# A change to a kernel

A Trainium2 kernel in raw Bass. Each change is traced through the code before it is run; then its result is given, and at the end why.

## The inputs

From the reference program:

~~~python
D_MODEL = 1024
BATCH = 1
SEQ = 256
DEPTH = 2
N_EVEN = (DEPTH + 1) // 2
N_ODD = DEPTH // 2
D_FF = 2816
RMS_EPS = 1e-6
ROPE_THETA = 10000.0
GLA_HEADS = 4
GLA_DK = 64
GLA_DV = 128
GLA_GATE_RANK = 16
GLA_GATE_TAU = 16.0
GLA_CHUNK = 64
POOL_WINDOWS = (2, 4, 8, 16)
POOL_GROUPS = 4
POOL_GROUP_DIM = 128
POOL_DIM = POOL_GROUPS * POOL_GROUP_DIM
ATT_HEADS = 8
ATT_KV_HEADS = 2
ATT_HEAD_DIM = 128
IDX_HEADS = 4
IDX_DIM = 64
TOPK_MAX = 256
Q_BLOCK = 128
EVEN_SIZES = (GLA_HEADS * GLA_DK, GLA_HEADS * GLA_DK, GLA_HEADS * GLA_DV, GLA_HEADS * GLA_DV, GLA_GATE_RANK, POOL_DIM)
EVEN_IN = sum(EVEN_SIZES)
EVEN_SPLITS = tuple(int(s) for s in np.cumsum(EVEN_SIZES)[:-1])
EVEN_MIX = GLA_HEADS * GLA_DV + POOL_DIM
ODD_SIZES = (ATT_HEADS * ATT_HEAD_DIM, ATT_KV_HEADS * ATT_HEAD_DIM, ATT_KV_HEADS * ATT_HEAD_DIM, IDX_HEADS * IDX_DIM, IDX_DIM, IDX_HEADS)
ODD_IN = sum(ODD_SIZES)
ODD_SPLITS = tuple(int(s) for s in np.cumsum(ODD_SIZES)[:-1])
DEPTH_2 = 1
def setup_inputs(seed=0):
    out = dict(first_inputs(seed))
    for name, value in second_inputs(seed + 1).items():
        if name != "x":
            out[name + "_2"] = value
    return out
def setup_inputs(seed=0):
    import zlib
    import numpy as np
    out = dict(_drawn_inputs(seed))
    spreads = {}
    factors = {'ffn2_norm': 3.265,
     'gla_out_norm': 3.535,
     'pool_scale': 2.679,
     'ffn1_norm_2': 6.562,
     'mix_norm_2': 8.0,
     'mla_q_lat_norm_2': 8.0,
     'mla_kv_lat_norm_2': 8.0,
     'mla_q_nope_gain_2': 8.0,
     'mla_q_rope_gain_2': 8.0,
     'mla_k_nope_gain_2': 8.0,
     'mla_k_rope_gain_2': 8.0,
     'fox_q_gain_2': 8.0,
     'fox_k_gain_2': 8.0,
     'b_gate_2': 37.188,
     'ffn2_norm_2': 7.416}
    for name, (base, spread) in spreads.items():
        noise = np.random.default_rng([zlib.crc32(name.encode()), seed]).standard_normal(out[name].shape)
        drawn = base * np.exp(spread * noise) if base else spread * noise
        out[name] = __import__('jax').numpy.asarray(drawn.astype(out[name].dtype))
    for name, factor in factors.items():
        out[name] = (out[name] * factor).astype(out[name].dtype)
    return out
~~~

## The kernel

This version passes the check below. Parts that the changes do not touch are left out, as marked.

~~~python
from contextlib import ExitStack
import numpy as np
import concourse.bass as bass
from concourse import mybir
ALU = mybir.AluOpType
ACT = mybir.ActivationFunctionType
AX = mybir.AxisListType.X
F32 = mybir.dt.float32
F32R = mybir.dt.float32r
I32 = mybir.dt.int32
D = 1024
FF = 2816
EPS = 1e-6
RAW = 4
SPLIT = 3
# ... lines 16 to 21 stand in the diff
    ident = np.eye(128, dtype=np.float32)
    masks = [np.tile(np.eye(128, dtype=np.int32), (1, 2))]
    for s in LEVELS:
        i = t[(t // s) % 2 == 1]
        m = (t[:, None] // (2 * s) == i[None, :] // (2 * s)) & ((t[:, None] // s) % 2 == 0)
        masks.append(np.tile(m.astype(np.int32), (1, 2)))
    masks = np.ascontiguousarray(np.concatenate(masks, axis=1))
    windows = np.zeros((4, 256, 256), np.float32)
    for g, w in enumerate((2, 4, 8, 16)):
# ... lines 31 to 53 left out
        self.sem, self.step, self.count, self.at, self.known = sem, step, 0, {}, False
    def mark(self, *names):
        self.count += self.step
        for n in names:
            assert self.at.get(n) == (self.count if self.known else None), n
            self.at[n] = self.count
        return self.sem
# ... lines 61 to 69 left out
    def wait_ge(self, sem, value):
        if self.seen.get(sem.name, 0) < value:
            self.seen[sem.name] = value
            self.e.wait_ge(sem, value)
class Counting:
    def op(self, *args, **kwargs):
        return self
    matmul = transpose = copy = mul = activation = tensor_tensor = tensor_scalar = tensor_copy = op
    scalar_tensor_tensor = tensor_reduce = tensor_tensor_scan = copy_predicated = reciprocal = op
    max = match_replace = memset = dma_start = then_inc = wait_ge = op
class Turned:
    def __init__(self, hi, lo):
        self.hi, self.lo = hi, lo
class Job:
# ... lines 84 to 105 stand in the diff
        self.SG = sb(self.name + "SG", [128, 2, 2, 512])
        self.H = sb(self.name + "H", [128, 2, 2, 512])
        for d in self.d:
            d.act = self.hT
def full_blocks(K):
    return [(k, min(4, (K - k) // 128), 128) for k in range(0, K, 512)]
def both(job):
    return [(job, i) for i in range(len(job.blocks))]
# ... lines 114 to 118 left out
def program(nc, T, out):
    with ExitStack() as ctx:
        def sb(name, shape, dt=F32, c=ctx):
            return c.enter_context(nc.sbuf_tensor(name, shape, dt))
        def signal(name, step=1):
            return Signal(ctx.enter_context(nc.semaphore(name)), step)
# ... lines 125 to 131 stand in the diff
        s_gate = signal("s_gate", 16)
        s_pos = signal("s_pos", 16)
        s_out = signal("s_out", 16)
        s_hi = signal("s_hi")
        s_lo = signal("s_lo")
        s_mm = signal("s_mm")
        s_turn = signal("s_turn")
# ... lines 139 to 145 stand in the diff
        wlo = sb("wlo", [128, SPLIT, 2048], F32R)
        X = sb("X", [128, 2, D])
        XT = Turned(sb("xt_hi", [128, 8, 256], F32R), sb("xt_lo", [128, 8, 256], F32R))
        YT = Turned(sb("yt_hi", [128, 8, 256], F32R), sb("yt_lo", [128, 8, 256], F32R))
        ident = sb("ident", [128, 128])
        early = ctx.enter_context(ExitStack())
        G = sb("G", [128, 128])
        junk = sb("junk", [128, 512])
# ... lines 154 to 158 left out
        RS = sb("RS", [128, 2])
# ... lines 160 to 175 left out
        g_out = col_jobs("gla_out", T["even_w_out"][0], D, [(0, 512), (512, 512)], YT, ("yt", "gla"))
# ... lines 177 to 180 left out
        d_out = col_jobs("dsa_out", T["odd_w_out"][0], D, [(0, 512), (512, 512)], YT, ("yt", "dsa"))
# ... lines 182 to 189 left out
        c_out = col_jobs("c_out", T["w_o_2"][0], D, [(0, 512), (512, 512)], XT, ("xt", "mixed"))
        def together(a, b):
            return [(a, 0), (b, 0), (a, 1), (b, 1)]
        plan = (a1.order() + together(ga, gqk) + both(gu) + both(gv) + both(gg) + together(*g_out)
# ... lines 194 to 199 left out
        for v, (job, i) in enumerate(plan):
            job.at[i] = v
        def pieces(v):
            job, i = plan[v]
            nk, wd = job.blocks[i][1], job.width
            if v < 2 or isinstance(job.blocks[i][2], tuple):
                return [((j,), job.rows(i, j), slice(j * wd, (j + 1) * wd)) for j in range(nk)]
            return [(tuple(range(nk)), job.blocks[i][2], slice(0, nk * wd))]
        pair_of = {}
        class Pair:
            def __init__(self, name):
                i = pair_of[name]
                self.ap = ps[:, 2 * i:2 * i + 2, :]
                self.flat = self.ap.rearrange("p b n -> p (b n)")
        gcols, at = {}, 0
# ... lines 215 to 232 left out
        for name, src, n in gain_rows:
# ... lines 234 to 242 left out
        rows0 = sb("rows0", [8, 128], F32, early)
        rows = sb("rows", [128, 128], F32, early)
        G0 = sb("G0", [128, 8], F32, early)
# ... lines 246 to 333 left out
        with ExitStack() as sc:
            LAT = sb("m_lat", [128, 2, 360], F32, sc)
            SG = sb("m_sg", [128, 2, 2048], F32, sc)
# ... lines 337 to 370 left out
        def sync(e):
            q = Waits(e)
            def load(v):
                job, i = plan[v]
                k0, nk, nr = job.blocks[i]
                s = s_raw[v % RAW]
                if v >= RAW:
                    q.wait_ge(*s_lo[v - RAW, "all"])
                if isinstance(nr, tuple):
                    (c0, wd), = job.cols
                    for j, n in enumerate(nr):
                        e.dma_start(raw[0:n, v % RAW, j * wd:(j + 1) * wd], job.w[k0 + 128 * j:k0 + 128 * j + n, c0:c0 + wd]).then_inc(
                            s.mark((v, j), *([v] if j == len(nr) - 1 else [])), 16)
# ... lines 384 to 408 stand in the diff
                g = gcols[name]
# ... lines 410 to 416 stand in the diff
                    q.wait_ge(*s_dve["x", "c2", n, tt])
                    e.dma_start(out[0, 128 * tt:128 * tt + 128, 512 * n:512 * n + 512],
                                X[:, tt, 512 * n:512 * n + 512]).then_inc(s_out.mark((n, tt)), 16)
            q.wait_ge(*s_out[1, 1])
        def tensor(e):
            q = Waits(e)
            idle = [(0, ()), (1, ()), (2, ()), (3, ())]
            def take(name):
                i, emptied = idle.pop(0)
                for mark in emptied:
                    q.wait_ge(*mark)
                pair_of[name] = i
                return Pair(name)
            def give(name, *emptied):
                idle.append((pair_of[name], emptied))
            def steps(job, i, j0=0, j1=4):
                v = job.at[i]
                k0, nk, _ = job.blocks[i]
                pair = take(job.name) if i == 0 and j0 == 0 else Pair(job.name)
                wd, end = job.width, i == len(job.blocks) - 1
                order = [(j, tt) for j in range(j0, min(j1, nk)) for tt in range(2)]
                if v == len(plan) - 1:
                    order = [(j, tt) for tt in range(2) for j in range(nk)]
                for j, tt in order:
                    kt, n = k0 // 128 + j + job.k_off, job.rows(i, j)
                    q.wait_ge(*s_dve[job.key, kt])
                    q.wait_ge(*s_lo[v, j])
                    hi_w, lo_w = (w[0:n, v % SPLIT, j * wd:(j + 1) * wd] for w in (whi, wlo))
                    h, l = (a[0:n, kt, 128 * tt:128 * tt + 128] for a in (job.act.hi, job.act.lo))
                    o = pair.ap[:, tt, 0:wd]
                    e.matmul(o, h, hi_w, start=i == 0 and j == 0, stop=False)
                    e.matmul(o, h, lo_w, start=False, stop=False)
                    t = e.matmul(o, l, hi_w, start=False, stop=end and j == nk - 1)
                    if j == nk - 1:
                        t.then_inc(s_mm.mark((v, tt), *([(job.name, tt)] if end else [])), 1)
            def turn(name, sources, key, kt0):
                pair = take(name)
                for b, halves in enumerate(sources):
                    n = halves[0].shape[1]
                    for tt in range(2):
                        t = e.transpose(pair.flat[0:n, 256 * b + 128 * tt:256 * b + 128 * tt + 128], halves[tt], ident[:, :])
# ... lines 458 to 470 stand in the diff
                            t = e.transpose(pair.ap[:, tt, 128 * b:128 * b + 128], f.H[:, c % 2, tt, 128 * b:128 * b + 128], ident[:, :])
# ... lines 472 to 478 stand in the diff
                steps(u[0], 0)
                steps(g[0], 1)
                steps(u[0], 1)
                combined(0)
                for c in range(1, 6):
                    steps(g[c], 0)
                    flip(c - 1)
# ... lines 486 to 493 stand in the diff
                steps(d[0], 0, 0, 3)
                flip(5)
# ... lines 496 to 499 left out
                if f is c2:
                    steps(d[1], 0)
                elif f is b2:
# ... lines 503 to 511 left out
            def gain_turn():
                pair = take("gains")
                q.wait_ge(*s_rows["all"])
                e.transpose(pair.ap[:, 0, 0:n_rows], rows[0:n_rows, :], ident[0:n_rows, 0:n_rows]).then_inc(s_turn.mark("gains"), 1)
                give("gains", s_dve["gains"])
            def position_turn():
                pair = take("pos")
                q.wait_ge(*s_dve["pos_f"])
                e.transpose(pair.flat[:, 0:4], pos_f[:, :], ident[0:4, 0:4]).then_inc(s_turn.mark("pos"), 1)
# ... lines 521 to 561 left out
            def gla():
                def decays():
# ... lines 564 to 571 left out
                    q.wait_ge(*s_mix["gla"])
# ... lines 573 to 585 left out
                def diagonal():
# ... lines 587 to 589 left out
                    for r in range(2):
                        for hp in range(2):
                            for tt in range(2):
                                p, tk = slice(64 * r, 64 * r + 64), slice(128 * tt, 128 * tt + 128)
                                c0 = 512 * r + 256 * hp + 128 * tt
# ... lines 595 to 597 left out
                def level(lv):
# ... lines 599 to 601 left out
                    for r in range(2):
                        for hp in range(2):
                            p = slice(64 * r, 64 * r + 64)
                            c0 = 512 * r + 256 * hp
# ... lines 606 to 672 left out
                steps(g_out[0], 0)
                steps(g_out[1], 0, 0, 2)
                q.wait_ge(*s_dve["O"])
                turn("got", [[O[:, tt, 128 * h:128 * h + 128] for tt in range(2)] for h in range(4)], ("yt", "gla"), 0)
# ... lines 677 to 685 stand in the diff
                    a, b = take("iq"), take("ik")
                    q.wait_ge(*s_dve["index", 1])
                    for h in range(4):
                        for tt in range(2):
                            t = e.transpose(a.flat[0:64, 256 * h + 128 * tt:256 * h + 128 * tt + 128],
                                            Iq[:, tt, 64 * h:64 * h + 64], ident[:, :])
                    t.then_inc(s_turn.mark("iq"), 1)
                    for tt in range(2):
                        t = e.transpose(b.flat[0:64, 128 * tt:128 * tt + 128], Iq[:, tt, 256:320], ident[:, :])
# ... lines 695 to 697 left out
                def index_scores():
# ... lines 699 to 702 left out
                    t.then_inc(s_turn.mark(("is", 1)), 1)
                    for h in range(4):
                        t = e.matmul(p0.flat[:, 128 * h:128 * h + 128], QIT[:, h, 0:128], KIT[:, 0:128], start=True, stop=True)
                    t.then_inc(s_turn.mark(("is", 0)), 1)
# ... lines 707 to 717 left out
                def query_turn(n):
# ... lines 719 to 722 left out
                    for h in range(4):
                        for tt in range(2):
                            c0 = 512 * n + 128 * h
# ... lines 726 to 766 left out
                steps(d_out[0], 0)
                steps(d_out[1], 0, 0, 2)
                probabilities(dat, 1, 1)
                steps(d_out[1], 0, 2, 3)
                head_values(1)
# ... lines 772 to 780 stand in the diff
                    q.wait_ge(*s_act["lat"])
                    turn("latt", [[LAT[:, tt, c:c + n] for tt in range(2)] for c, n in ((0, 128), (128, 64), (192, 128))], ("yt", "lat"), 0)
                    pair = take("ft")
                    q.wait_ge(*s_dve["ft"])
                    for tt in range(2):
                        t = e.transpose(pair.ap[0:80, 1, 128 * tt:128 * tt + 128], FT[:, tt, :], ident[:, :])
                    t.then_inc(s_turn.mark("ft"), 1)
                    give("ft", s_dve["fz"])
                def head_turn(name, buf, at_, n, g):
                    pair = take(name)
                    for h in range(4):
                        for tt in range(2):
                            c0 = at_(4 * g + h)
# ... lines 794 to 902 left out
                steps(c_out[0], 0)
                steps(c_out[1], 0, 0, 2)
                mixed_turn(1)
# ... lines 906 to 924 stand in the diff
            ffn(b1)
            dsa()
            ffn(b2)
            ffn(c1)
            mla()
            ffn(c2)
        def scalar(e):
            q = Waits(e)
            at_unit = [0]
            def unit():
                v = at_unit[0]
                at_unit[0] += 1
                if v < len(plan):
                    for js, n, c in pieces(v):
                        high(v, js, n, c)
            def high(v, js, n, c):
                q.wait_ge(*(s_first[js[0]][0] if v == 0 else s_raw[v % RAW][v]))
                if v >= SPLIT:
                    q.wait_ge(*s_mm[v - SPLIT, 1])
                e.copy(whi[0:n, v % SPLIT, c], raw[0:n, v % RAW, c]).then_inc(s_hi.mark(*[(v, j) for j in js]), 1)
            def turned(name, act, kt0, gains, rows=(128,) * 4):
                pair = Pair(name)
                q.wait_ge(*s_turn[name])
                for b in range(0, len(rows), 2):
                    for i in range(b, min(b + 2, len(rows))):
                        n = rows[i]
                        t = e.mul(act.hi[0:n, kt0 + i, :], pair.flat[0:n, 256 * i:256 * i + 256], 1.0 if gains is None else gains(i)[0:n, :])
                    t.then_inc(s_act.mark((name, "hi", b)), 1)
            def turn_x(x, n):
# ... lines 954 to 960 stand in the diff
                    q.wait_ge(*s_act.now())
                    e.activation(junk[:, :], X[:, tt, 512 * n:512 * n + 512], ACT.Square,
                                 accum_out=ssq[:, tt, n:n + 1]).then_inc(s_act.mark(("sq", x, n, tt)), 1)
            def scaled(name, dst, job, rs, lo=0, hi=None):
                q.wait_ge(*s_mm[job.name, 1])
                pair = Pair(job.name)
                for tt in range(2):
                    t = e.mul(dst(tt), pair.ap[:, tt, lo:hi or job.width], rs[:, tt:tt + 1])
                t.then_inc(s_act.mark(name), 1)
# ... lines 970 to 976 stand in the diff
                    if c >= 2:
                        q.wait_ge(*s_dve["H", name, c - 2, 1])
                    for tt in range(2):
# ... lines 980 to 986 stand in the diff
                        e.copy(f.hT.hi[:, 4 * c:4 * c + nq, 128 * tt:128 * tt + 128],
                               pair.ap[:, tt, 0:128 * nq].rearrange("p (q t) -> p q t", q=nq)).then_inc(s_act.mark(("hh", name, c, tt)), 1)
                unit()
                turn_x(f.x, 1)
                unit()
                if f is a1:
# ... lines 993 to 995 left out
                if f is c1:
# ... lines 997 to 1000 left out
                for c in range(1, 6):
                    unit()
                    flip(c - 1)
# ... lines 1004 to 1011 stand in the diff
                for i in range(1, 6):
                    unit()
                if f is not c2:
                    squares(name, 0)
                unit()
                if f is not c2:
                    turn_x(name, 0)
# ... lines 1019 to 1037 left out
            def probabilities(at, g, before=None):
# ... lines 1039 to 1042 left out
                e.copy(at.P0[:, :, :], Pair((name, "p", g, 0)).flat.rearrange("p (h t) -> p h t", h=4)).then_inc(s_act.mark((name, "P0", g)), 1)
            def gla():
# ... lines 1045 to 1067 left out
                e.mul(gQT[:, :, :], Pair("qkt").flat[:, 0:512].rearrange("p (h t) -> p h t", h=2), 0.125).then_inc(s_act.mark("gqt"), 1)
# ... lines 1069 to 1076 left out
                e.copy(PT[:, :, :], Pair("pools").flat.rearrange("p (g t) -> p g t", g=4)).then_inc(s_act.mark("pt"), 1)
# ... lines 1078 to 1091 left out
                pair = Pair("go")
                for i in range(8):
# ... lines 1094 to 1096 left out
                    q.wait_ge(*s_act["gsq", i - 4] if i >= 4 else s_act["sq", "a1", 1, 1])
                    e.activation(junk[:, c], pair.ap[:, tt, c], ACT.Square, accum_out=s8[:, i:i + 1]).then_inc(s_act.mark(("gsq", i)), 1)
                unit()
# ... lines 1100 to 1108 stand in the diff
                    q.wait_ge(*s_turn["dqt", n])
                    e.copy(dQT[:, 4 * n:4 * n + 4, :], Pair(("dqt", n)).flat.rearrange("p (h t) -> p h t", h=4)).then_inc(s_act.mark(("dqt", n)), 1)
                unit()
                turn_x("b1", 1)
# ... lines 1113 to 1115 left out
                scaled("di", lambda tt: Iq[:, tt, :], di, RS)
# ... lines 1117 to 1120 left out
                e.copy(QIT[:, :, :], Pair("iq").flat[0:64, :].rearrange("p (h t) -> p h t", h=4)).then_inc(s_act.mark("qit"), 1)
                q.wait_ge(*s_turn["ik"])
                e.copy(KIT[:, :], Pair("ik").flat[0:64, 0:256]).then_inc(s_act.mark("kit"), 1)
                for tt, dst in ((1, R1), (0, R0)):
                    w = 128 * (tt + 1)
                    q.wait_ge(*s_turn["is", tt])
# ... lines 1127 to 1130 left out
                e.copy(dKT[:, :, :], Pair("dkt").flat[:, 0:512].rearrange("p (g t) -> p g t", g=2)).then_inc(s_act.mark("dkt"), 1)
# ... lines 1132 to 1139 left out
                scaled("dv", lambda tt: dV[:, tt, :], dv, RS)
# ... lines 1141 to 1143 left out
                softmax(dat, 1, 1)
                unit()
                unit()
# ... lines 1147 to 1155 stand in the diff
                    for i, x in enumerate(norm_views[name]):
                        n = x.shape[2]
                        dst = norm_room[i % 2][:, 0:8 * n].rearrange("p (h n) -> p h n", h=8)
# ... lines 1159 to 1169 left out
                def mla_turn(g):
                    q.wait_ge(*s_turn["m_", "s", ("f", 1), 0])
                    q.wait_ge(*s_turn["mq", g])
                    e.copy(mQT[:, 4 * g:4 * g + 4, :], Pair(("mq", g)).flat[0:96, :].rearrange("p (h t) -> p h t", h=4)).then_inc(s_act.mark(("mq", g)), 1)
# ... lines 1174 to 1229 left out
                e.copy(mKT[64:96, :, :], bc(Pair("krt").ap[64:96, 0, 0:256], 1, 8)).then_inc(s_act.mark("krt"), 1)
# ... lines 1231 to 1240 left out
                q.wait_ge(*s_dve["gate", 3])
                for i in (1, 0):
                    for tt in range(2):
                        t = e.activation(SG[:, tt, 1024 * i:1024 * i + 1024], SG[:, tt, 1024 * i:1024 * i + 1024], ACT.Sigmoid)
# ... lines 1245 to 1250 left out
                turned(("mixt", 0), XT, 0, None)
                unit()
# ... lines 1253 to 1269 stand in the diff
            ffn(a2)
            ffn(b1)
            dsa()
            ffn(b2)
            ffn(c1)
            mla()
            ffn(c2)
        def vector(e):
# ... lines 1278 to 1282 left out
            def unit():
                v = at_unit[0]
                at_unit[0] += 1
                if v < len(plan):
                    ps_ = pieces(v)
                    for p in ps_:
                        low(v, *p, done=p is ps_[-1])
            def low(v, js, n, c, done):
                q.wait_ge(*s_hi[v, js[0]])
                e.tensor_tensor(wlo[0:n, v % SPLIT, c], raw[0:n, v % RAW, c], whi[0:n, v % SPLIT, c].bitcast(F32),
                                ALU.subtract).then_inc(s_lo.mark(*[(v, j) for j in js], *([(v, "all")] if done else [])), 1)
            def turned(name, key, act, kt0, gains, rows=(128,) * 4):
                pair = Pair(name)
                for b in range(0, len(rows), 2):
                    q.wait_ge(*s_act[name, "hi", b])
                    for i in range(b, min(b + 2, len(rows))):
                        n = rows[i]
                        src, h, l = pair.flat[0:n, 256 * i:256 * i + 256], act.hi[0:n, kt0 + i, :], act.lo[0:n, kt0 + i, :]
# ... lines 1301 to 1305 left out
            def turn_x(x, n):
                turned(("xt", x, n), ("xt", x), XT, 4 * n, lambda i: gains_of[x](4 * n + i))
            def rsqrt(src, n, scales, dst, name):
                v, a, b, y = nv[:, 0:n], na[:, 0:n], nb[:, 0:n], ny[:, 0:n]
                q.wait_ge(*norm_done[0])
                for c, m, s in scales:
                    e.tensor_scalar(nv[:, c:c + m], src[:, c:c + m], s, EPS, ALU.mult, ALU.add).then_inc(s_dve.mark(), 1)
# ... lines 1313 to 1316 left out
                for c in (1.0, 1.0 / 4, 1.0 / 16):
# ... lines 1318 to 1322 left out
                    e.scalar_tensor_tensor(y, b, 3.0, y, ALU.subtract, ALU.mult).then_inc(s_dve.mark(), 1)
# ... lines 1324 to 1333 left out
            def add_to_x(version, n, job, scale, turned_x, squared):
                pair = Pair(job.name)
                q.wait_ge(*s_turn["xt", turned_x, n])
                q.wait_ge(*s_act["sq", squared, n, 1])
                for tt in range(2):
                    q.wait_ge(*s_mm[job.name, tt])
                    xs = X[:, tt, 512 * n:512 * n + 512]
                    e.scalar_tensor_tensor(xs, pair.ap[:, tt, :], scale, xs, ALU.mult, ALU.add).then_inc(s_dve.mark(("x", version, n, tt)), 1)
            def ffn(f, rs=None):
# ... lines 1343 to 1359 stand in the diff
                        hh, ll = (a[:, 4 * c:4 * c + nq, 128 * tt:128 * tt + 128] for a in (f.hT.hi, f.hT.lo))
                        src = pair.ap[:, tt, 0:128 * nq].rearrange("p (q t) -> p q t", q=nq)
                        names = [((name, "ht"), 4 * c + i) for i in range(nq)] if tt == 1 else []
                        e.tensor_tensor(ll, src, hh.bitcast(F32), ALU.subtract).then_inc(s_dve.mark(*names), 1)
                unit()
                turn_x(f.x, 1)
                unit()
                if f is a1:
                    row_scale("in", RS, ("rs", "in"))
# ... lines 1369 to 1371 left out
                if f is c1:
# ... lines 1373 to 1375 left out
                for c in range(1, 6):
                    unit()
                    flip(c - 1)
# ... lines 1379 to 1386 stand in the diff
                unit()
                flip(5)
# ... lines 1389 to 1392 left out
                if f is not c2:
                    turn_x(name, 0)
# ... lines 1395 to 1399 left out
            def second_scale():
                row_scale("b2", RF, "rf")
                q.wait_ge(*s_mix["fin"])
                for m in range(2):
                    q.wait_ge(*s_turn["xt", "b2", m])
# ... lines 1405 to 1409 left out
            def third_scale():
                row_scale("fin", RS, "rs_fin")
                after_mine()
                e.tensor_tensor(RS[:, :], RS[:, :], RF[:, :], ALU.mult).then_inc(s_dve.mark(("rs", "b2")), 1)
            def all_gains():
                q.wait_ge(*s_turn["gains"])
                e.tensor_copy(G[:, 0:n_rows], Pair("gains").ap[:, 0, 0:n_rows]).then_inc(s_dve.mark(), 1)
# ... lines 1417 to 1420 left out
            def rotation_tables():
                q.wait_ge(*s_pos["all"])
                e.tensor_copy(pos_f[:, :], pos_i[:, :]).then_inc(s_dve.mark("pos_f"), 1)
                q.wait_ge(*s_turn["pos"])
                e.tensor_copy(pos[:, :], Pair("pos").flat[:, 0:4]).then_inc(s_dve.mark("pos"), 1)
# ... lines 1426 to 1436 left out
                e.tensor_scalar(kk[:, :, :], kk[:, :, :], MAGIC, None, ALU.subtract).then_inc(s_dve.mark(), 1)
# ... lines 1438 to 1456 left out
            def rotate(x, heads, f0, step, f, spare, tt, name):
# ... lines 1458 to 1460 left out
                for dst, src, table in parts:
                    e.tensor_tensor(dst, src, table, ALU.mult).then_inc(s_dve.mark(), 1)
                after_mine()
                e.tensor_tensor(x, a, b, ALU.add).then_inc(s_dve.mark(name), 1)
            def logits(at, g, i, scale, over, before=None):
                name = at.name
                for tt in (1, 0):
# ... lines 1468 to 1472 left out
                    src = Pair((name, "s", g, tt)).flat[:, 0:4 * w].rearrange("p (h s) -> p h s", h=4)
                    e.scalar_tensor_tensor(L, src, scale, bc(over[:, tt, 0:w], 1, 4), ALU.mult, ALU.add).then_inc(s_dve.mark((name, "L", g, tt)), 1)
# ... lines 1475 to 1487 left out
            def probabilities(at, g, before=None):
# ... lines 1489 to 1492 left out
                e.tensor_copy(at.P1[:, :, :], Pair((name, "p", g, 1)).flat[:, 0:512].rearrange("p (h t) -> p h t", h=4)).then_inc(s_dve.mark((name, "P1", g)), 1)
            def gla():
                def level_in(lv):
# ... lines 1496 to 1502 left out
                    e.tensor_tensor(dv_, bv, bv[:, :, s - 1:s].broadcast_to([128, n, 2 * s]), ALU.subtract).then_inc(s_dve.mark(("df", lv)), 1)
                def place(lv):
                    src = Pair(("lv", lv)).flat.rearrange("p (h n) -> p h n", h=4)
                    q.wait_ge(*s_turn["lv", lv])
                    if lv == 8:
                        e.tensor_copy(STX[:, :, :], src[:, :, 0:128]).then_inc(s_dve.mark(("picked", 8)), 1)
                        return
                    m = bc(masks[:, 256 * lv if lv == 0 else 256 + 128 * (lv - 1):256 + 128 * lv], 1, 4)
                    if lv == 0:
                        q.wait_ge(*s_mix["gla"])
                        q.wait_ge(*s_pool["st"])
                        e.copy_predicated(ST[:, :, :, :].rearrange("p h a i -> p h (a i)"), m, src).then_inc(s_dve.mark(("picked", 0)), 1)
# ... lines 1515 to 1530 left out
                e.tensor_copy(ALT[:, :], Pair("alt").flat[0:16, 0:256]).then_inc(s_dve.mark("alt"), 1)
# ... lines 1532 to 1541 left out
                e.tensor_copy(gKT[:, :, :], Pair("qkt").flat[:, 512:1024].rearrange("p (h t) -> p h t", h=2)).then_inc(s_dve.mark("gkt"), 1)
# ... lines 1543 to 1568 left out
                for tt in range(2):
                    for h in range(4):
                        c = slice(128 * h, 128 * h + 128)
                        e.scalar_tensor_tensor(O[:, tt, c], Pair("go").ap[:, tt, c], r8[:, 4 * tt + h:4 * tt + h + 1], GA[:, tt, c],
                                               ALU.mult, ALU.mult).then_inc(s_dve.mark(*(["O"] if (tt, h) == (1, 3) else [])), 1)
                unit()
                unit()
# ... lines 1576 to 1583 stand in the diff
                held = {1: [I2[:, 1, 0:256], I3[:, 1, 0:256]], 0: [I2[:, 0, 0:128], I3[:, 0, 0:128]]}
                def select():
                    for _ in range(2):
# ... lines 1587 to 1615 left out
                q.wait_ge(*s_rows["all"])
# ... lines 1617 to 1639 left out
                turned(("d_", "v", 0), ("yt", "dsa"), YT, 0, None)
# ... lines 1641 to 1643 left out
                unit()
                unit()
                probabilities(dat, 1, 0)
# ... lines 1647 to 1654 stand in the diff
                def head_norm(name, on_pool):
                    views = norm_views[name]
                    for i, x in enumerate(views):
                        n = x.shape[2]
                        src = norm_room[i % 2][:, 0:8 * n].rearrange("p (h n) -> p h n", h=8)
                        q.wait_ge(*s_act["hnsq", name, i])
                        q.wait_ge(*norm_done[0])
                        e.tensor_reduce(s24[:, 8 * i:8 * i + 8], src, AX, ALU.add).then_inc(s_dve.mark(("hns", name, i)), 1)
# ... lines 1663 to 1672 left out
                def gate(i):
                    pair = Pair(gate2[i].name)
                    q.wait_ge(*s_mm[gate2[i].name, 1])
                    q.wait_ge(*s_gate["all"])
                    for tt in range(2):
                        x = SG[:, tt, 512 * i:512 * i + 512]
                        e.scalar_tensor_tensor(x, pair.ap[:, tt, :], RS[:, tt:tt + 1], x, ALU.mult, ALU.add).then_inc(
# ... lines 1680 to 1695 left out
                q.wait_ge(*s_gate["all"])
# ... lines 1697 to 1759 left out
                for n in range(2):
# ... lines 1761 to 1765 left out
                    for tt in range(2):
                        gs = SG[:, tt, 512 * n:512 * n + 512]
                        e.tensor_tensor(gs, Pair(bm[n].name).ap[:, tt, :], gs, ALU.mult).then_inc(s_dve.mark(*([("gated", n)] if tt else [])), 1)
                        after_mine()
                        e.tensor_tensor(mixed[n][:, tt, :], mixed[n][:, tt, :], gs, ALU.add).then_inc(s_dve.mark(*([("mixed", n)] if tt else [])), 1)
                unit()
                unit()
# ... lines 1773 to 1791 stand in the diff
            gla()
            ffn(a2)
            ffn(b1)
            dsa()
            ffn(b2)
            ffn(c1, "fin")
            mla()
            ffn(c2)
        def gpsimd(e):
# ... lines 1801 to 1803 left out
            def rotate(x, heads, f0, step, f, spare, tt, name):
# ... lines 1805 to 1808 left out
                for dst, src, table in parts:
                    e.tensor_tensor(dst, src, table, ALU.mult).then_inc(s_pool.mark(), 1)
# ... lines 1811 to 1816 left out
            def gla():
                phase_done(a1)
                e.dma_start(masks[:, :], T["c_masks"]).then_inc(s_mix.mark(), 16)
                e.dma_start(win0[:, :, :], T["c_win0"].rearrange("p (g t) -> p g t", g=4)).then_inc(s_mix.mark(), 16)
                e.dma_start(win1[:, :, :], T["c_win1"].rearrange("p (g t) -> p g t", g=4)).then_inc(s_mix.mark(), 16)
                e.dma_start(pw[:, :, :], T["pool_w"][0].rearrange("g c d -> c g d")).then_inc(s_mix.mark(), 16)
                e.dma_start(gw[:, :], T["gla_gate_w"][0]).then_inc(s_mix.mark("gla"), 16)
# ... lines 1824 to 1842 left out
            def dsa():
# ... lines 1844 to 1851 left out
            def mla():
                phase_done(c1)
                e.dma_start(fc[:, :], T["c_forget"]).then_inc(s_gate.mark(), 16)
                e.dma_start(rope_gain[:, 0, :], T["mla_q_rope_gain_2"][0].partition_broadcast(128)).then_inc(s_gate.mark(), 16)
                e.dma_start(rope_gain[:, 1, :], T["mla_k_rope_gain_2"][0].partition_broadcast(128)).then_inc(s_gate.mark(), 16)
                for tt in range(2):
                    e.dma_start(SG[:, tt, :], T["b_gate_2"][0].rearrange("a b -> (a b)").partition_broadcast(128)).then_inc(
# ... lines 1859 to 1874 left out
                q.wait_ge(*s_gate["all"])
# ... lines 1876 to 1890 left out
            e.dma_start(pos_i[0:2, :], T["positions"].rearrange("a (t p) -> (a t) p", p=128)).then_inc(s_pos.mark(), 16)
            e.dma_start(pos_i[2:4, :], T["positions_2"].rearrange("a (t p) -> (a t) p", p=128)).then_inc(s_pos.mark(), 16)
            e.dma_start(inv[:, :], T["c_inv"]).then_inc(s_pos.mark("all"), 16)
            gla()
            dsa()
            q.wait_ge(*s_mm[d_out[1].at[1], 1])
            q.wait_ge(*s_act["sq", "dsa", 1, 1])
            q.wait_ge(*s_dve["rs", "dsa"])
            e.dma_start(final_gain[:, :], T["final_norm"].partition_broadcast(128)).then_inc(s_mix.mark("fin"), 16)
# ... lines 1900 to 1906 left out
        def _(e):
            sync(e)
        @block.tensor
        def _(e):
            tensor(e)
        @block.vector
        def _(e):
            vector(e)
        @block.scalar
        def _(e):
            scalar(e)
        @block.gpsimd
        def _(e):
# ... lines 1920 to 1927 left out
def kernel(**inputs):
# ... lines 1929 to 1931 left out
    arrays, T = {}, {}
# ... lines 1933 to 1936 left out
    for name, a in arrays.items():
        T[name[3:]] = nc.dram_tensor(name, a.shape, mybir.dt.from_np(a.dtype), kind="ExternalInput").ap()
# ... lines 1939 to 1942 left out
~~~

## The check

Each version is built for the chip and then run in the instruction-level simulator with its race detector on. The run must end, and the outputs must be finite and agree with the reference within bounds. A version can fail by a data race, a semaphore race, a deadlock, NaN or inf, wrong values, a read of memory that it has not written, or a refusal by the build. The simulator fills memory that was never written with NaN and refuses most reads of bytes that still belong to an earlier tile.

## Change 1, to the kernel above

~~~diff
--- before.py
+++ after.py
@@ -16,6 +16,7 @@
 HIDE = -1.0e30
 OUTSIDE = -1.0e38
 PICKED = -3.0e38
+WARM = 4
 LEVELS = [1, 2, 4, 8, 16, 32, 64]
 def constants():
     t = np.arange(128)
@@ -84,22 +85,26 @@
     def __init__(self, name, w, blocks, cols, act, key, k_off=0):
         self.name, self.w, self.blocks, self.cols = name, w, blocks, cols
         self.act, self.key, self.k_off, self.at = act, key, k_off, {}
-        self.width = sum(n for _, n in cols)
+        self.width = sum(c[1] for c in cols)
     def rows(self, i, j):
         rows = self.blocks[i][2]
         return rows[j] if isinstance(rows, tuple) else rows
 class Ffn:
     def __init__(self, name, x, gate, g0, up, u0, down, XT):
         self.name, self.x = name, x
-        chunks = [(c, min(512, FF - c)) for c in range(0, FF, 512)]
-        self.g = [Job(f"{name}g{i}", gate, full_blocks(D), [(g0 + c, n)], XT, ("xt", x)) for i, (c, n) in enumerate(chunks)]
-        self.u = [Job(f"{name}u{i}", up, full_blocks(D), [(u0 + c, n)], XT, ("xt", x)) for i, (c, n) in enumerate(chunks)]
+        self.widths = [512] * 5 + [256]
+        self.g = [Job(f"{name}g{i}", gate, full_blocks(D), [(g0 + 512 * i, 512)], XT, ("xt", x)) for i in range(5)]
+        self.u = [Job(f"{name}u{i}", up, full_blocks(D), [(u0 + 512 * i, 512)], XT, ("xt", x)) for i in range(5)]
+        tail = Job(f"{name}t", gate, full_blocks(D), [(g0 + 2560, 256), (u0 + 2560, 256, up)], XT, ("xt", x))
+        self.g.append(tail)
+        self.u.append(tail)
         self.d = [Job(f"{name}d{i}", down, full_blocks(FF), [(512 * i, 512)], None, (name, "ht")) for i in range(2)]
     def order(self):
         g, u = self.g, self.u
         o = [(g[0], 0), (u[0], 0), (g[0], 1), (u[0], 1)]
-        for c in range(1, 6):
+        for c in range(1, 5):
             o += [(g[c], 0), (g[c], 1), (u[c], 0), (u[c], 1)]
+        o += [(g[5], 0), (g[5], 1)]
         return o + [(d, i) for d in self.d for i in range(6)]
     def room(self, sb):
         self.hT = Turned(sb(self.name + "ht_hi", [128, 22, 256], F32R), sb(self.name + "ht_lo", [128, 22, 256], F32R))
@@ -125,7 +130,8 @@
         ps = ctx.enter_context(nc.psum_tensor("ps", [128, 8, 512], F32))
         s_raw = [signal(f"s_raw{i}", 16) for i in range(RAW)]
         s_first = [signal(f"s_first{j}", 16) for j in range(4)]
-        s_x = [signal(f"s_x{n}", 16) for n in range(2)]
+        s_xp = [signal(f"s_x0{j}", 16) for j in range(4)]
+        s_x1 = signal("s_x1", 16)
         s_const = signal("s_const", 16)
         s_rows = signal("s_rows", 16)
         s_mix = signal("s_mix", 16)
@@ -139,7 +145,7 @@
         s_act = signal("s_act")
         s_dve = signal("s_dve")
         s_pool = signal("s_pool")
-        signals = s_raw + s_first + s_x + [s_const, s_rows, s_mix, s_gate, s_pos, s_out,
+        signals = s_raw + s_first + s_xp + [s_x1, s_const, s_rows, s_mix, s_gate, s_pos, s_out,
                                            s_hi, s_lo, s_mm, s_turn, s_act, s_dve, s_pool]
         raw = sb("raw", [128, RAW, 2048])
         whi = sb("whi", [128, SPLIT, 2048], F32R)
@@ -384,25 +390,17 @@
                     return
                 slot = raw[0:nr, v % RAW, 0:nk * job.width].rearrange("p (k n) -> p k n", k=nk)
                 at = 0
-                for c0, n in job.cols:
-                    src = job.w[k0:k0 + nk * nr, c0:c0 + n].rearrange("(k p) n -> p k n", p=nr)
-                    e.dma_start(slot[:, :, at:at + n], src).then_inc(s.mark((v, c0), *([v] if at + n == job.width else [])), 16)
+                for c0, n, *own in job.cols:
+                    src = (own or [job.w])[0][k0:k0 + nk * nr, c0:c0 + n].rearrange("(k p) n -> p k n", p=nr)
+                    e.dma_start(slot[:, :, at:at + n], src).then_inc(s.mark((v, at), *([v] if at + n == job.width else [])), 16)
                     at += n
-            def load_first():
-                job, _ = plan[0]
-                c0, n = job.cols[0]
-                for j in range(4):
-                    e.dma_start(raw[:, 0, j * n:(j + 1) * n], job.w[128 * j:128 * j + 128, c0:c0 + n]).then_inc(s_first[j].mark(0), 16)
-            def load_x(n):
-                e.dma_start(X[:, :, 512 * n:512 * n + 512],
-                            T["x"][0].rearrange("(t p) d -> p t d", p=128)[:, :, 512 * n:512 * n + 512]).then_inc(s_x[n].mark("x"), 16)
-            e.dma_start(ident[:, :], T["c_ident"]).then_inc(s_const.mark("ident"), 16)
-            e.dma_start(rows0[:, :], T["ffn1_norm"][0].rearrange("(a b) -> a b", b=128)).then_inc(s_const.mark("all"), 16)
-            load_x(0)
-            load_first()
+            x = T["x"][0].rearrange("(t p) d -> p t d", p=128)
+            for j in range(4):
+                e.dma_start(X[:, :, 128 * j:128 * j + 128], x[:, :, 128 * j:128 * j + 128]).then_inc(s_xp[j].mark("x"), 16)
             load(1)
-            load_x(1)
+            e.dma_start(X[:, :, 512:1024], x[:, :, 512:1024]).then_inc(s_x1.mark("x"), 16)
             load(2)
+            load(3)
             e.dma_start(causal[:, :, :], T["c_causal"].rearrange("p (b s) -> p b s", b=2)).then_inc(s_rows.mark("causal"), 16)
             q.wait_ge(*s_dve["rows"])
             for name, src, n in gain_rows:
@@ -410,7 +408,7 @@
                 e.dma_start(rows[g:g + n, 0:src.shape[1]], src).then_inc(s_rows.mark(name), 16)
             for c in (64, 72):
                 e.dma_start(rows[n_rows - 1:n_rows, c:c + 8], T["fox_b_f_2"]).then_inc(s_rows.mark(*(["all"] if c == 72 else [])), 16)
-            for v in range(3, len(plan)):
+            for v in range(4, len(plan)):
                 load(v)
             for n in range(2):
                 for tt in range(2):
@@ -458,13 +456,13 @@
                 t.then_inc(s_turn.mark(name), 1)
                 give(name, s_dve[key, kt0 + len(sources) - 1])
             def turn_x(x, n):
-                q.wait_ge(*(s_x[n]["x"] if x == "in" else s_dve["x", x, n, 1]))
+                q.wait_ge(*(s_x1["x"] if x == "in" else s_dve["x", x, n, 1]))
                 turn(("xt", x, n), [[X[:, tt, (4 * n + b) * 128:(4 * n + b + 1) * 128] for tt in range(2)] for b in range(4)], ("xt", x), 4 * n)
             def ffn(f):
                 name, g, u, d = f.name, f.g, f.u, f.d
                 def flip(c):
                     pair = take(("h", name, c))
-                    nq = g[c].width // 128
+                    nq = f.widths[c] // 128
                     for tt in range(2):
                         q.wait_ge(*s_dve["H", name, c, tt])
                         for b in range(nq):
@@ -472,7 +470,8 @@
                         t.then_inc(s_turn.mark(("h", name, c, tt)), 1)
                     give(("h", name, c), s_dve[(name, "ht"), 4 * c])
                 def combined(c):
-                    give(g[c].name, s_act["silu", name, c, 1])
+                    if c < 5:
+                        give(g[c].name, s_act["silu", name, c, 1])
                     give(u[c].name, s_dve["H", name, c, 1])
                 steps(g[0], 0)
                 turn_x(f.x, 1)
@@ -486,8 +485,9 @@
                     steps(g[c], 1)
                     if f is a1 and c == 3:
                         position_turn()
-                    steps(u[c], 0)
-                    steps(u[c], 1)
+                    if c < 5:
+                        steps(u[c], 0)
+                        steps(u[c], 1)
                     if f is a1 and c == 2:
                         gain_turn()
                     combined(c)
@@ -677,9 +677,9 @@
                 steps(g_out[1], 0, 2)
                 steps(g_out[0], 1)
                 give(g_out[0].name, s_dve["x", "gla", 0, 1])
-                steps(g_out[1], 1, 0, 3)
+                steps(g_out[1], 1, 0, 2)
                 turn_x("gla", 0)
-                steps(g_out[1], 1, 3)
+                steps(g_out[1], 1, 2)
                 give(g_out[1].name, s_dve["x", "gla", 1, 1])
             def dsa():
                 def index_turn():
@@ -772,9 +772,9 @@
                 steps(d_out[1], 0, 3)
                 steps(d_out[0], 1)
                 give(d_out[0].name, s_dve["x", "dsa", 0, 1])
-                steps(d_out[1], 1, 0, 3)
+                steps(d_out[1], 1, 0, 2)
                 turn_x("dsa", 0)
-                steps(d_out[1], 1, 3)
+                steps(d_out[1], 1, 2)
                 give(d_out[1].name, s_dve["x", "dsa", 1, 1])
             def mla():
                 def lat_turn():
@@ -906,19 +906,32 @@
                 steps(c_out[1], 0, 2)
                 steps(c_out[0], 1)
                 give(c_out[0].name, s_dve["x", "mla", 0, 1])
-                steps(c_out[1], 1, 0, 3)
+                steps(c_out[1], 1, 0, 2)
                 turn_x("mla", 0)
-                steps(c_out[1], 1, 3)
+                steps(c_out[1], 1, 2)
                 give(c_out[1].name, s_dve["x", "mla", 1, 1])
             def mixed_turn(n):
                 q.wait_ge(*s_dve["mixed", n])
                 src = (FQ, FK)[n]
                 turn(("mixt", n), [[src[:, tt, 128 * b:128 * b + 128] for tt in range(2)] for b in range(4)], ("xt", "mixed"), 4 * n)
+            warm = take("warm")
+            q.wait_ge(*s_dve["warm"])
+            for i in range(WARM):
+                t = e.matmul(warm.ap[:, i % 2, :], junk[:, 0:128], junk[:, :], start=True, stop=True)
+            t.then_inc(s_turn.mark("warm"), 1)
+            give("warm", s_turn["warm"])
             q.wait_ge(*s_const["all"])
             pair = take("g0")
             e.transpose(pair.ap[:, 0, 0:8], rows0[:, :], ident[0:8, 0:8]).then_inc(s_turn.mark("g0"), 1)
             give("g0", s_dve["g0"])
-            turn_x("in", 0)
+            for j in range(4):
+                pair = take(("x0", j // 2)) if j % 2 == 0 else pair
+                q.wait_ge(*s_xp[j]["x"])
+                for tt in range(2):
+                    t = e.transpose(pair.ap[:, j % 2, 128 * tt:128 * tt + 128], X[:, tt, 128 * j:128 * j + 128], ident[:, :])
+                t.then_inc(s_turn.mark(("x0", j), *([("xt", "in", 0)] if j == 3 else [])), 1)
+                if j % 2:
+                    give(("x0", j // 2), s_dve[("xt", "in"), j])
             ffn(a1)
             gla()
             ffn(a2)
@@ -954,7 +967,11 @@
                 q.wait_ge(*s_dve["g0" if x == "in" else "gains"])
                 turned(("xt", x, n), XT, 4 * n, lambda i: gains_of[x](4 * n + i))
             def squares(x, n):
-                q.wait_ge(*(s_x[n]["x"] if x == "in" else s_dve["x", x, n, 1]))
+                if x == "in":
+                    for s in s_xp + [s_x1]:
+                        q.wait_ge(*s["x"])
+                else:
+                    q.wait_ge(*s_dve["x", x, n, 1])
                 if before_rs[x]:
                     q.wait_ge(*s_dve["ssum", before_rs[x]])
                 for tt in range(2):
@@ -970,7 +987,7 @@
             def ffn(f):
                 name, g, u = f.name, f.g, f.u
                 def silus(c):
-                    s, w = c % 2, g[c].width
+                    s, w = c % 2, f.widths[c]
                     pair = Pair(g[c].name)
                     q.wait_ge(*s_mm[g[c].name, 1])
                     q.wait_ge(*s_dve["rs", f.x])
@@ -980,7 +997,7 @@
                         e.activation(f.SG[:, s, tt, 0:w], pair.ap[:, tt, 0:w], ACT.Silu,
                                      scale=RS[:, tt:tt + 1]).then_inc(s_act.mark(("silu", name, c, tt)), 1)
                 def flip(c):
-                    nq = g[c].width // 128
+                    nq = f.widths[c] // 128
                     pair = Pair(("h", name, c))
                     for tt in range(2):
                         q.wait_ge(*s_turn["h", name, c, tt])
@@ -1004,8 +1021,9 @@
                     unit()
                     if f is a1 and c == 3:
                         rotation_tables()
-                    unit()
-                    unit()
+                    if c < 5:
+                        unit()
+                        unit()
                     silus(c)
                 unit()
                 flip(5)
@@ -1100,9 +1118,9 @@
                 unit()
                 turned("got", YT, 0, lambda i: gain("gon", i))
                 unit()
+                turn_x("gla", 0)
+                unit()
                 squares("gla", 0)
-                unit()
-                turn_x("gla", 0)
                 squares("gla", 1)
             def dsa():
                 def query_turn(n):
@@ -1147,9 +1165,9 @@
                 probabilities(dat, 1, 0)
                 turned(("d_", "v", 1), YT, 4, None)
                 unit()
+                turn_x("dsa", 0)
+                unit()
                 squares("dsa", 0)
-                unit()
-                turn_x("dsa", 0)
                 squares("dsa", 1)
             def mla():
                 def norm_squares(name):
@@ -1253,17 +1271,23 @@
                 unit()
                 turned(("mixt", 1), XT, 4, None)
                 unit()
+                turn_x("mla", 0)
+                unit()
                 q.wait_ge(*s_dve["hns", "k", 0])
                 squares("mla", 0)
-                unit()
-                turn_x("mla", 0)
                 squares("mla", 1)
-            pcs = pieces(0)
-            high(0, *pcs[0])
+            job, _ = plan[0]
+            c0, n = job.cols[0]
+            e.dma_start(ident[:, :], T["c_ident"]).then_inc(s_const.mark("ident"), 16)
+            e.dma_start(rows0[:, :], T["ffn1_norm"][0].rearrange("(a b) -> a b", b=128)).then_inc(s_const.mark("all"), 16)
+            for j in range(4):
+                e.dma_start(raw[:, 0, j * n:(j + 1) * n], job.w[128 * j:128 * j + 128, c0:c0 + n]).then_inc(s_first[j].mark(0), 16)
+            q.wait_ge(*s_dve["g0"])
+            for j, p in enumerate(pieces(0)):
+                q.wait_ge(*s_turn["x0", j])
+                e.mul(XT.hi[:, j, :], Pair(("x0", j // 2)).ap[:, j % 2, 0:256], G0[:, j:j + 1]).then_inc(s_act.mark(("x0", j)), 1)
+                high(0, *p)
             at_unit[0] = 1
-            turn_x("in", 0)
-            for p in pcs[1:]:
-                high(0, *p)
             unit()
             ffn(a1)
             gla()
@@ -1343,17 +1367,17 @@
                 name, g, u, d = f.name, f.g, f.u, f.d
                 rs = rs or f.x
                 def combine(c):
-                    s, w = c % 2, g[c].width
+                    s, w, up0 = c % 2, f.widths[c], 0 if c < 5 else 256
                     pair = Pair(u[c].name)
                     q.wait_ge(*s_mm[u[c].name, 1])
                     if c >= 2:
                         q.wait_ge(*s_turn["h", name, c - 2, 1])
                     for tt in range(2):
                         q.wait_ge(*s_act["silu", name, c, tt])
-                        e.scalar_tensor_tensor(f.H[:, s, tt, 0:w], pair.ap[:, tt, 0:w], RS[:, tt:tt + 1], f.SG[:, s, tt, 0:w],
+                        e.scalar_tensor_tensor(f.H[:, s, tt, 0:w], pair.ap[:, tt, up0:up0 + w], RS[:, tt:tt + 1], f.SG[:, s, tt, 0:w],
                                                ALU.mult, ALU.mult).then_inc(s_dve.mark(("H", name, c, tt)), 1)
                 def flip(c):
-                    nq = g[c].width // 128
+                    nq = f.widths[c] // 128
                     pair = Pair(("h", name, c))
                     for tt in range(2):
                         q.wait_ge(*s_act["hh", name, c, tt])
@@ -1379,8 +1403,9 @@
                     unit()
                     if f is a1 and c == 3:
                         rotation_tables()
-                    unit()
-                    unit()
+                    if c < 5:
+                        unit()
+                        unit()
                     if f is a1 and c == 2:
                         all_gains()
                     combine(c)
@@ -1576,8 +1601,8 @@
                 turned("got", ("yt", "gla"), YT, 0, lambda i: gain("gon", i))
                 unit()
                 add_to_x("gla", 0, g_out[0], 1.0, "a1", "a1")
-                unit()
                 turn_x("gla", 0)
+                unit()
                 add_to_x("gla", 1, g_out[1], 1.0, "a1", "a1")
                 row_scale("gla", RS, ("rs", "gla"))
             def dsa():
@@ -1647,8 +1672,8 @@
                 turned(("d_", "v", 1), ("yt", "dsa"), YT, 4, None)
                 unit()
                 add_to_x("dsa", 0, d_out[0], 1.0, "b1", "b1")
-                unit()
                 turn_x("dsa", 0)
+                unit()
                 add_to_x("dsa", 1, d_out[1], 1.0, "b1", "b1")
                 row_scale("dsa", RS, ("rs", "dsa"))
             def mla():
@@ -1773,19 +1798,20 @@
                 turned(("mixt", 1), ("xt", "mixed"), XT, 4, None)
                 unit()
                 add_to_x("mla", 0, c_out[0], 1.0, "c1", "c1")
-                unit()
                 turn_x("mla", 0)
+                unit()
                 add_to_x("mla", 1, c_out[1], 1.0, "c1", "c1")
                 row_scale("mla", RS, ("rs", "mla"))
+            e.memset(junk[:, :], 0.0).then_inc(s_dve.mark("warm"), 1)
             e.memset(rows[:, :], 0.0).then_inc(s_dve.mark("rows"), 1)
-            pcs = pieces(0)
-            low(0, *pcs[0], done=False)
             q.wait_ge(*s_turn["g0"])
             e.tensor_copy(G0[:, :], Pair("g0").ap[:, 0, 0:8]).then_inc(s_dve.mark("g0"), 1)
             after_mine()
-            turn_x("in", 0)
-            for p in pcs[1:]:
-                low(0, *p, done=p is pcs[-1])
+            for j, p in enumerate(pieces(0)):
+                q.wait_ge(*s_act["x0", j])
+                e.scalar_tensor_tensor(XT.lo[:, j, :], Pair(("x0", j // 2)).ap[:, j % 2, 0:256], G0[:, j:j + 1], XT.hi[:, j, :].bitcast(F32),
+                                       ALU.mult, ALU.subtract).then_inc(s_dve.mark((("xt", "in"), j)), 1)
+                low(0, *p, done=j == 3)
             at_unit[0] = 1
             unit()
             ffn(a1)
~~~

### Trace

1. Hunks in diff order.
 - `WARM = 4`.
 - `Job.width` sums `c[1]`. `Ffn` merges gate and up chunk 5 into a job `t` of width 512, shared by `g[5]` and `u[5]`; `order` loses two blocks.
 - `s_x` becomes `s_xp[0..3]` plus `s_x1`, both listed in `signals`.
 - Sync: `load` accepts an own weight and marks `(v, at)`; X comes in four pieces plus a half; `load(3)` moves earlier; the ident, rows0 and first-weight DMAs leave.
 - Tensor: `turn_x`, `flip` widths, `combined`, two fewer steps at c=5, three `turn_x` calls one block-step earlier, warm matmuls, per-piece first transposes.
 - Scalar: `squares`, `silus`, `flip`, unit counts, `turn_x` before a unit in three phases, new DMAs and prologue.
 - Vector: `combine` with `up0`, unit counts, the same reorderings, a junk memset, new prologue.

2. Merged load. For `t`, `cols` is `[(g0+2560,256),(u0+2560,256,up)]`, so width is 512 and a block fills raw columns 0:2048.
 - First trip: at=0, `own` is empty, `job.w` is gate. Second: at=256, `own=[up]`. The marks are `(v,0)`, then `(v,256)` with `v`, since 256+256 equals 512.
 - Could the names collide if g0 equals u0? The key is now `at`, so no. `high` waits for `s_raw[v % RAW][v]`, the total of both DMAs; the DMA page of the Trainium skill warns that intermediate counts prove nothing, and no intermediate count is waited for here.
 - `(c0, wd), = job.cols` runs only for tuple row counts, which `full_blocks` never gives.

3. Merged compute. `steps(g[5],0)` takes the pair; each bank holds gate in 0:256 and up in 256:512, accumulated together with start only at i=0, j=0.
 - `silus(5)` reads `0:w` with w=256; `combine(5)` reads 256:512 and waits for `s_act["silu", name, 5, tt]`.
 - Can ACT and DVE meet in one bank? DVE reads tt=0's bank after ACT has left it, while ACT is in tt=1's bank. Different banks, closed.
 - `combined(5)` gives the shared name once, after H tt=1, which follows both readers. No double give.

4. Counts. The plan has 4+16+2+12=34 blocks per ffn instead of 36. Scalar and vector each run four units for c=1..4 and two for c=5, so the two-block lead holds.
 - c=1 covers local v=4..7, c=4 covers 16..19, c=5 covers 20 and 21.
 - `silus(5)` waits for the matmul of 21, whose `s_lo` comes from vector before `combine(5)`. `high(22)` waits for `s_mm[19,1]`, already behind. No cycle.

5. PSUM pairs. Prologue: warm 0, g0 1, x0/0 2, x0/1 3.
 - `g[0]` takes 0 (waits `s_turn["warm"]`); `turn_x` 1 takes 1 (g0); `u[0]` takes 2 (xt in,1); then `g[1]` takes 3 (xt in,3).
 - At a steady chunk start the idle list is [u(c-2), h(c-2), g(c-1), u(c-1)]. At c=5, t takes u3's pair, h4 takes h3's, d0 takes g4's, h5 takes u4's. Every awaited mark comes earlier. Closed.

6. Prologue DMAs on scalar. Ident and rows0 share `s_const`; tensor waits for the total, 32. The four weight pieces have their own `s_first[j]`, and `high(0,(j,),…)` waits for the matching one.
 - Is raw slot 0 overwritten too soon? `load(4)` waits for `s_lo[0,"all"]`, marked by `low` with `done=j==3` after reading. Slots 1, 2 and 3 are fresh.
 - Scalar waits for g0 only after issuing the DMAs that g0 needs. No deadlock.

7. Junk. Vector memsets all 512 columns; tensor waits for `warm` before fp32 matmuls into banks 0 and 1, each 512 columns, one bank.
 - Could `squares` overwrite junk while tensor reads it? Scalar has waited for `s_turn["x0",0]`, which counts past `warm`; the TensorE page of the Trainium skill states that MATMULs complete in program order. The memset precedes g0 on `s_dve`, also waited for. Closed.

8. First XT. For j=0, tensor waits for `s_xp[0]` and writes bank 4; j=1 bank 5; j=2 bank 6; j=3 bank 7.
 - Scalar reads bank `j % 2` of the pair after `s_turn["x0",j]`, vector after `s_act["x0",j]`. While one engine reads bank 4 the next piece is in bank 5, so no collision.
 - Marks `(("xt","in"),j)` match `s_dve[job.key, kt]` in `steps`. `("xt","in",0)` is still marked on `s_turn` for `add_to_x`. G0 is read on vector after `after_mine()`. The subtract has one PSUM input.
 - `squares("in",…)` waits for all five X semaphores.

9. Earlier `turn_x` in gla, dsa and mla. Let V be the last out-projection block.
 - Tensor's `turn_x` needs `s_lo` of V and half 0 of `x`, both issued by vector before its own `turn_x`. Scalar before it needs `high(V+1)`, which waits for `s_mm[V-2,1]`, already behind. Then `high(V+2)` waits for V-1. No cycle.
 - Does mla overwrite XT while `c_out` still reads it? `turn_x("mla",0)` writes kt 0..3. The remaining `steps(c_out[1],1,2)` reads kt 6 and 7, and all block-0 steps precede the transposes in tensor's order. Disjoint, closed.
 - `squares` now runs after `turn_x` and one more unit; its consumer, `row_scale`, follows on vector after `add_to_x` 1, which waits only for older squares. In mla the `hns` wait still stands before `squares`. Closed.

10. Leftovers. Names that become locals of `scalar` (`job`, `c0`, `n` and `j` among them) clash with no printed inner function. Whether an omitted line still names `s_x` or a removed mark cannot be seen.

11. Weighing: no step produced a fault. The riskiest new access is the early write of XT kt 0..3 in mla beside live `c_out` matmuls; `kt = k0 // 128 + j`, with k0=512, closes it. The forecast is a run that ends with matching outputs.

Verdict before the run: it passes the check (chance of passing: 88 in 100).

### Result

The version passed the check. It also gave the right result on a Trainium2 chip.

## Why change 1 passed

A near version failed with a data race:

~~~text
PsumBankConflict: PSUM bank conflict (core 0): Activation READ(ps) and the earlier PE WRITE(ps) both use PSUM bank 4, partitions 0-31, and nothing orders them: the earlier instruction is PE instruction #9 and engine Activation is only synchronized with PE instructions through #7.
Prior Instruction I-632 :  PE Matmult out=[dt.float32@ps_set+2432:[[4096, 128], [1, 128]]] in=[dt.float32@ident_set:[[128, 128], [1, 128]], dt.float32@X_set+1152:[[2048, 128], [1, 128]]] start_tensor_calc=True stop_tensor_calc=True is_transpose=True tile_size=(128, 128) tile_position=(0, 0)  update:S[s_turn]++1
[cut]
~~~

From that version to this one:

~~~diff
--- before.py
+++ after.py
@@ -925,11 +925,12 @@
             e.transpose(pair.ap[:, 0, 0:8], rows0[:, :], ident[0:8, 0:8]).then_inc(s_turn.mark("g0"), 1)
             give("g0", s_dve["g0"])
-            pair = take("x0")
             for j in range(4):
+                pair = take(("x0", j // 2)) if j % 2 == 0 else pair
                 q.wait_ge(*s_xp[j]["x"])
                 for tt in range(2):
-                    t = e.transpose(pair.flat[:, 256 * j + 128 * tt:256 * j + 128 * tt + 128], X[:, tt, 128 * j:128 * j + 128], ident[:, :])
+                    t = e.transpose(pair.ap[:, j % 2, 128 * tt:128 * tt + 128], X[:, tt, 128 * j:128 * j + 128], ident[:, :])
                 t.then_inc(s_turn.mark(("x0", j), *([("xt", "in", 0)] if j == 3 else [])), 1)
-            give("x0", s_dve[("xt", "in"), 3])
+                if j % 2:
+                    give(("x0", j // 2), s_dve[("xt", "in"), j])
             ffn(a1)
             gla()
@@ -1285,5 +1286,5 @@
             for j, p in enumerate(pieces(0)):
                 q.wait_ge(*s_turn["x0", j])
-                e.mul(XT.hi[:, j, :], Pair("x0").flat[:, 256 * j:256 * j + 256], G0[:, j:j + 1]).then_inc(s_act.mark(("x0", j)), 1)
+                e.mul(XT.hi[:, j, :], Pair(("x0", j // 2)).ap[:, j % 2, 0:256], G0[:, j:j + 1]).then_inc(s_act.mark(("x0", j)), 1)
                 high(0, *p)
             at_unit[0] = 1
@@ -1809,5 +1810,5 @@
             for j, p in enumerate(pieces(0)):
                 q.wait_ge(*s_act["x0", j])
-                e.scalar_tensor_tensor(XT.lo[:, j, :], Pair("x0").flat[:, 256 * j:256 * j + 256], G0[:, j:j + 1], XT.hi[:, j, :].bitcast(F32),
+                e.scalar_tensor_tensor(XT.lo[:, j, :], Pair(("x0", j // 2)).ap[:, j % 2, 0:256], G0[:, j:j + 1], XT.hi[:, j, :].bitcast(F32),
                                        ALU.mult, ALU.subtract).then_inc(s_dve.mark((("xt", "in"), j)), 1)
                 low(0, *p, done=j == 3)
~~~

The riskiest place is the new prologue, where TensorE is still transposing later pieces of X while ScalarE already reads earlier ones. The deciding rule is stated by the message and by the PSUM page of the Trainium skill: two engines may not touch one bank in the same partitions unless something orders them, even at different columns.

The line that keeps it is `pair = take(("x0", j // 2)) if j % 2 == 0 else pair`, with the output at `pair.ap[:, j % 2, ...]`. Pieces 0 to 3 land in banks 4, 5, 6 and 7. ScalarE reads each bank after `s_turn["x0", j]`, and VectorE reads it after `s_act["x0", j]`.

The near version used `pair.flat[:, 256 * j + ...]` in one pair, so pieces 0 and 1 shared bank 4. The message names that write: offset 2432 is 2048 + 256 + 128, hence j=1, tt=1. With four warm matmuls, the g0 transpose and two transposes for piece 0, that write is PE instruction #9. Activation is synchronized through #7, the end of piece 0, so its read is the `mul` for j=0, the one PSUM read that ScalarE makes between its waits for pieces 0 and 1. Pieces 2 and 3 shared bank 5 in the same way (not run to a message).

The trace in hindsight. The forecast was right. Step 8 decided it: the four banks and the order from transpose to `mul` to subtract recount correctly.

Step 5 is false for a1: "At a steady chunk start the idle list is [u(c-2), h(c-2), g(c-1), u(c-1)]". `gain_turn` takes a pair at c=2, so at c=3 the list is [h1, gains, g2, u2]. It returns to the stated form by c=5 if `position_turn` gives its pair back, which is on a left-out line.

Step 4's "two-block lead" and step 9's lead of V+1 rest partly on left-out `unit()` calls. The pass settles both in the simulator, and step 10's doubt about leftover names.

To carry over. When a change lets ScalarE read PSUM pieces while TensorE is still writing later ones, work out the bank of each piece (512 fp32 columns per bank), not only its columns, and check that no piece still being written shares a bank with one being read.
